# A change to a kernel

A Trainium2 kernel in raw Bass. Each change is traced through the code before it is run; then its result is given, and at the end why.

## The inputs

From the reference program:

~~~python
D_MODEL = 1024
BATCH = 1
SEQ = 1024
DEPTH = 1
DEC_BATCH = 8
DEC_SEQ = 4
PAST_LEN = 4096
PAGE_SIZE = 128
N_HEADS = 8
HEAD_DIM = 64
N_KV_HEADS = 2
N_IDX_HEADS = 4
IDX_DIM = 64
CONV_DIM = 512
CONV_WIDTH = 3
D_FF = 2816
N_META = 16
TOPK_MAX = 256
TOPK_FRACTION = 4
Q_BLOCK = 128
ROPE_THETA = 500000.0
ROPE_FRACTION = 4
NORM_EPS = 1e-6
kernel_name = "dsa_shortconv_gated_hybrid_step"
_drawn_inputs = setup_inputs
def setup_inputs(seed: int = 0) -> dict:
    key = jax.random.key(seed)
    ks = jax.random.split(key, 24)
    n_pages = PAST_LEN // PAGE_SIZE
    n_used = DEC_BATCH * n_pages
    n_pool = n_used + n_used // 4
    f32 = jnp.float32
    nrm = lambda k, shp, s: jax.random.normal(k, shp, f32) * s
    page_table = jax.random.permutation(ks[0], n_pool)[:n_used].reshape(DEC_BATCH, n_pages).astype(jnp.int32)
    return {
        "x_prompt": nrm(ks[1], (BATCH, SEQ, D_MODEL), 1.0),
        "x_sample": nrm(ks[2], (DEC_BATCH, DEC_SEQ, D_MODEL), 1.0),
        "cache_k": nrm(ks[3], (DEPTH, n_pool, PAGE_SIZE, N_KV_HEADS, HEAD_DIM), 1.0),
        "cache_v": nrm(ks[4], (DEPTH, n_pool, PAGE_SIZE, N_KV_HEADS, HEAD_DIM), 1.0),
        "cache_kidx": nrm(ks[5], (DEPTH, n_pool, PAGE_SIZE, IDX_DIM), 1.0),
        "state_conv": nrm(ks[6], (DEPTH, DEC_BATCH, CONV_WIDTH - 1, CONV_DIM), 1.0),
        "state_ffn_conv": nrm(ks[7], (DEPTH, DEC_BATCH, CONV_WIDTH - 1, D_FF), 1.0),
        "page_table": page_table,
        "meta_tokens": nrm(ks[8], (N_META, D_MODEL), 1.0),
        "w_in": nrm(ks[9], (DEPTH, D_MODEL, _proj_width()), D_MODEL ** -0.5),
        "w_pa": nrm(ks[10], (DEPTH, N_HEADS * HEAD_DIM, D_MODEL), (N_HEADS * HEAD_DIM) ** -0.5),
        "w_pb": nrm(ks[11], (DEPTH, CONV_DIM, D_MODEL), CONV_DIM ** -0.5),
        "w_o": nrm(ks[12], (DEPTH, D_MODEL, D_MODEL), D_MODEL ** -0.5),
        "conv_w": nrm(ks[13], (DEPTH, CONV_WIDTH, CONV_DIM), CONV_WIDTH ** -0.5),
        "norm1": 1.0 + nrm(ks[14], (DEPTH, D_MODEL), 0.01),
        "norm2": 1.0 + nrm(ks[15], (DEPTH, D_MODEL), 0.01),
        "ffn_up": nrm(ks[16], (DEPTH, D_MODEL, 2 * D_FF), D_MODEL ** -0.5),
        "ffn_conv_w": nrm(ks[17], (DEPTH, CONV_WIDTH, D_FF), CONV_WIDTH ** -0.5),
        "ffn_down": nrm(ks[18], (DEPTH, D_FF, D_MODEL), D_FF ** -0.5),
        "norm_final": 1.0 + nrm(ks[19], (D_MODEL,), 0.01),
    }
def setup_inputs(seed=0):
    import zlib
    import numpy as np
    out = dict(_drawn_inputs(seed))
    spreads = {}
    factors = {'norm1': 4.08,
     'norm2': 32.346,
     'norm_final': 32.218,
     'cache_k': 4.153,
     'cache_v': 4.668,
     'cache_kidx': 4.337}
    for name, (base, spread) in spreads.items():
        noise = np.random.default_rng([zlib.crc32(name.encode()), seed]).standard_normal(out[name].shape)
        drawn = base * np.exp(spread * noise) if base else spread * noise
        out[name] = __import__('jax').numpy.asarray(drawn.astype(out[name].dtype))
    for name, factor in factors.items():
        out[name] = (out[name] * factor).astype(out[name].dtype)
    return out
~~~

## The kernel

This version passes the check below. Parts that the changes do not touch are left out, as marked.

~~~python
import numpy as np
import concourse.bass as bass
from concourse import mybir
from collections import namedtuple
from contextlib import ExitStack
F32 = mybir.dt.float32
F32R = mybir.dt.float32r
BF16 = mybir.dt.bfloat16
U8 = mybir.dt.uint8
I32 = mybir.dt.int32
U32 = mybir.dt.uint32
ACT = mybir.ActivationFunctionType
# ... lines 13 to 15 left out
SEQ = 1024
META = 16
TP = SEQ + META
NB, DS = 8, 4
NS = NB * DS
PAST, PAGE = 4096, 128
# ... lines 22 to 25 left out
TW = 3 * CH
KB = D // 128
H, HD, NKV, G = 8, 64, 2, 4
NIH = 4
# ... lines 30 to 36 left out
NEG = -3.0e38
BIG = 1.0e30
QC, KC, VC, QIC, KIC, WIC = 0, 512, 640, 768, 1024, 1088
CBC, CCC, CXC, GAC, GBC = 1092, 1604, 2116, 2628, 3652
PW = 4676
NT = 9
ROWS = [128] * 8 + [TOK - 1024]
QROWS = [128] * 8 + [TP - 1024]
NK = [min(128 * (i + 1), TP) for i in range(NT)]
# ... lines 46 to 52 left out
MOFF = []
# ... lines 54 to 58 left out
SQ = PAST // 4
# ... lines 60 to 65 left out
NGA = PAST // GATHER
PPG = GATHER // PAGE
GRP = 512
NGRP = PAST // GRP
# ... lines 70 to 77 left out
class Map:
    R0 = BASE
    R1 = R0 + KB * TW * 4
    W = R1 + 2 * KB * TW * 4
    C = W + 9 * 4096
# ... lines 83 to 87 left out
        self.nc, self.at, self.end = nc, at, end
# ... lines 89 to 112 left out
def after(eng, sem, n):
    if isinstance(n, int):
        if n > 0:
            eng.wait_ge(sem, n)
    else:
        eng.wait_ge(sem, n)
def chunks(n, size=512):
    return [(a, min(size, n - a)) for a in range(0, n, size)]
# ... lines 121 to 134 left out
        self.rows = c("gather_rows", [128, NB * NGA], U32)
# ... lines 136 to 159 left out
    def flat(self, bank, n, rows=128):
        return self.ps[:].rearrange("p b c -> p (b c)")[0:rows, 512 * bank:512 * bank + n]
def tri(ap):
    return ap.rearrange("p (c n) -> p c n", c=3)
def split_product(pe, core, out_set, kblocks, wh, wl, bh, bl, rows=128, before=None):
    last = None
# ... lines 166 to 176 left out
    half = HD // 8
# ... lines 178 to 226 left out
    rows = [r2(f"x_rows{s}", [128, D]) for s in range(3)]
# ... lines 228 to 241 left out
        ins = core.i
# ... lines 243 to 351 left out
        last = pe.matmul(core.flat(7, 16, ROWS[t])[:, t:t + 1], total[:, 128 * t:128 * t + ROWS[t]],
                         core.c["ones"][:, 0:1], start=True, stop=True)
# ... lines 354 to 359 left out
def norm_stage(nc, core, which, name, ahead, total=None):
# ... lines 361 to 365 left out
    diagonal, scaled, hi, lo_even, lo_odd = sem("diagonal"), sem("scaled"), sem("hi"), sem("lo_even"), sem("lo_odd")
# ... lines 367 to 419 left out
    def __init__(self, core, sem, free, start=0):
        self.core, self.free, self.start = core, free, start
# ... lines 422 to 426 left out
        for (a, b, m), src in pieces:
            dst = self.core.wr[slot][:, a:b].rearrange("p (k m) -> p k m", m=m)
            sp.dma_start(dst, src).then_inc(self.arrived[slot], 16)
    def hi(self, act, n, slot, arrived, used, width=1024):
        act.wait_ge(self.arrived[slot], arrived)
        after(act, used, self.free(n))
        act.activation(self.core.wh[slot][:, 0:width], self.core.wr[slot][:, 0:width], ACT.Copy)\
            .then_inc(self.hi_done, 1)
    def lo(self, eng, n, slot, width=1024):
# ... lines 436 to 439 left out
        core = self.core
# ... lines 441 to 451 left out
        for n, (_, pieces) in enumerate(self.loads):
# ... lines 453 to 455 left out
    def hi(self, act, n):
        if n < len(self.loads):
            self.w.hi(act, n, n, 16 * len(self.loads[n][1]), None, self.loads[n][0])
# ... lines 459 to 506 left out
        self.mask = c("mask", [128, MW], BF16)
        self.smask = c("sample_mask", [128, SSW], BF16)
        self.qs = c("q_samples", [128, NB, 32])
        self.vh = c("v_hi", [128, NT, 128], F32R)
        self.vl = c("v_lo", [128, NT, 128], F32R)
# ... lines 512 to 515 left out
        self.row = [d(f"row{u}", [128, TW + 2]) for u in range(6)]
# ... lines 517 to 531 left out
        self.raw = [self.raw_qkv[:, u, 0:TW] for u in range(2 + G)]
# ... lines 533 to 540 left out
        self.kqh, self.kql = ([t[:, u, 0:TW] for u in range(1 + G)] for t in (self.kq_hi, self.kq_lo))
# ... lines 542 to 547 left out
        qb = QB0 + i
# ... lines 549 to 553 left out
        at = [Map.W + 3 * 4096 + size * x for x in range(12)]
# ... lines 555 to 557 left out
        self.core = core
        self.src = core.i["cache_kidx"].rearrange("a n (s q) d -> (a n s) (q d)", q=RUN)
# ... lines 560 to 566 left out
        at = (4 * sg + b4) * NGA + q
# ... lines 568 to 574 left out
    raw = [nc.alloc_sbuf_tensor_at(f"raw{u}", [128, TW], F32, offset=Map.R0 + 3 * 4320 + u * 4320) for u in range(3)]
# ... lines 576 to 579 left out
    kqh = [r(f"index_hi{u}", [128, TW], F32R) for u in range(2)]
    kql = [r(f"index_lo{u}", [128, TW], F32R) for u in range(2)]
# ... lines 582 to 589 left out
        scored, relued, summed, masked = sem("scored"), sem("relued"), sem("summed"), sem("masked")
        swapped, hi, lo, doubled = sem("swapped"), sem("hi"), sem("lo"), sem("doubled")
# ... lines 592 to 763 left out
def sample_index_stage(nc, core, hd, ahead):
# ... lines 765 to 772 left out
    with ExitStack() as ctx:
# ... lines 774 to 787 left out
        with nc.Block() as block:
            @block.sync
            def _(sp):
                n, at = QROWS[NT - 1], SOFF[NT - 1]
                for c in range(PACK):
                    for twice in range(2):
                        row = NS * c + n * twice
# ... lines 795 to 798 left out
            def _(pool):
# ... lines 800 to 809 left out
            def _(pe):
# ... lines 811 to 841 left out
            def _(act):
# ... lines 843 to 854 left out
            def _(dve):
                dve.memset(hd.ss[0:96, SQ:SSW], NEG)
                for rnd in range(rounds + 1):
# ... lines 858 to 861 left out
                    if rnd and rnd % 2 == 0:
                        q = rnd // 2 - 1
                        dve.wait_ge(summed, q + 1)
                        dst = hd.ss[32 * q:32 * q + 32, 0:SQ].rearrange("t (p j a) -> t a j p", j=pairs, a=2)
                        sums = core.flat(6, 1024)[32 * q:32 * q + 32, :].rearrange("t (a j p) -> t a j p", a=2, j=pairs)
# ... lines 867 to 872 left out
class Search:
    LINKS = 5 + NSEL - 2
    def __init__(self, core, hd, dve, own, counted, folded):
        self.core, self.hd, self.dve = core, hd, dve
        self.own, self.counted, self.folded = own, counted, folded
        self.at = 0
    def link(self, ins):
        ins.then_inc(self.own, 1)
        self.at = self.at + 1
    def sync(self):
        self.dve.wait_ge(self.own, self.at)
    def count(self, value, nth):
        hd = self.hd
        for x, i in enumerate([NSEL - 1, NSEL - 2, *range(NSEL - 2)]):
# ... lines 887 to 891 left out
            ins = self.dve.tensor_scalar(hd.junk[x % 2][:, 0:part.shape[1]], part, value(i), None,
# ... lines 893 to 898 left out
        hd, last = self.hd, NSEL - 2
# ... lines 900 to 905 left out
        hd, dve = self.hd, self.dve
# ... lines 907 to 929 left out
        hd = self.hd
# ... lines 931 to 934 left out
        hd = self.hd
# ... lines 936 to 946 left out
def gate_stage(nc, core, hd, w):
# ... lines 948 to 961 left out
    with ExitStack() as ctx:
        sem = Sems(nc, ctx, "gt")
        ready, free_a, free_d = sem("acc_ready"), sem("acc_free_a"), sem("acc_free_d")
        own, counted, folded = sem("own"), sem("counted"), sem("folded")
# ... lines 966 to 976 left out
        stored, zeroed, hi, v_hi = sem("stored"), sem("zeroed"), sem("hi"), sem("v_hi")
# ... lines 978 to 982 left out
        first = [CCC, CXC, CBC]
# ... lines 984 to 989 left out
        def masks(dve, find, turn):
# ... lines 991 to 1004 left out
            def places(i):
# ... lines 1006 to 1009 left out
                width = hd.part(i).shape[1]
# ... lines 1011 to 1014 left out
            for i in MASKS:
                part, kth = hd.part(i), kthf[:, i:i + 1]
                e, s = places(i)
                width = part.shape[1]
# ... lines 1019 to 1037 left out
        with nc.Block() as block:
            @block.sync
            def _(sp):
# ... lines 1041 to 1052 left out
                for m in range(2 + G):
# ... lines 1054 to 1058 left out
                    dst = core.wr[n % 3][:].rearrange("p (k v d) -> p k v d", k=KB, v=NKV)
# ... lines 1060 to 1090 left out
            def _(pe):
# ... lines 1092 to 1127 left out
                def rotate(u):
                    src, dst = of_rope(u)
# ... lines 1130 to 1181 left out
            def _(act):
# ... lines 1183 to 1193 left out
                with act.Fori(0, pairs) as i:
                    for part in range(6):
# ... lines 1196 to 1205 left out
                        row = act.snap(2 * i + jj)
# ... lines 1207 to 1214 left out
                def scale(x):
# ... lines 1216 to 1227 left out
                for m in range(third):
# ... lines 1229 to 1234 left out
                    act.mul(tri(hd.raw[m]), core.acc(n % 2), 1.0 if m < 2 else SM).then_inc(free_a, 1)
# ... lines 1236 to 1253 left out
                for u in range(1 + G):
                    act.wait_ge(*((roped, u + 1) if u < G else (roped_last, 1)))
                    act.activation(hd.kqh[u][:], of_rope(u)[0], ACT.Copy, scale=1.0 if u else -1.0).then_inc(hi, 1)
                    if u == 2:
                        scale(7)
                        act.wait_ge(short_stored, 16 * PACK * (G // 2))
                        for rows, tiles in v_parts:
                            ins = act.activation(hd.vh[rows, tiles, :], hd.v[rows, tiles, :], ACT.Copy)
                        ins.then_inc(v_hi, 1)
            @block.gpsimd
            def _(pool):
# ... lines 1265 to 1287 left out
                pool.memset(hd.mask[:, 0:MOFF[QB0]], 0.0).then_inc(causal, 1)
# ... lines 1289 to 1294 left out
                for x in range(1 + G):
# ... lines 1296 to 1298 left out
                    if x < G:
                        pool.wait_ge(sined, x + 1)
                        pool.wait_ge(cosined, x + 1)
                        pool.tensor_tensor(head, head, hd.sined[:], ALU.add).then_inc(roped, 1)
# ... lines 1303 to 1311 left out
            def _(dve):
                find = Search(core, hd, dve, own, counted, folded)
                find.start()
                steps = 1
# ... lines 1316 to 1369 left out
                def low(u):
                    dve.wait_ge(hi, u + 1)
# ... lines 1372 to 1385 left out
                dve.tensor_tensor(head, head, hd.sined[:], ALU.add).then_inc(roped_last, 1)
# ... lines 1387 to 1390 left out
                for v in range(NKV):
                    half = slice(64 * v, 64 * v + 64)
                    for g in range(G):
                        at = 16 * v + 4 * g
                        dve.tensor_copy(hd.qs[half, :, at:at + 4],
                                        hd.raw_qkv[half, 2 + g, TP:TOK].rearrange("p (b t) -> p b t", t=DS))
def attention_stage(nc, core, hd, ahead, block):
# ... lines 1398 to 1407 stand in the diff
    inv = behind("inverse_sums_wide", [128, G, NKV, 64])
    last_q = [behind(f"last_queries{x}", [128, G, 16], F32R) for x in range(2)]
    r0 = At(nc, Map.R0, Map.R0 + G * TW * 4)
    r2 = At(nc, Map.R2, Map.R2 + 4 * TW * 4 + 4 * TP)
# ... lines 1412 to 1419 left out
    got.append(r1("gathered_kv7", [128, RUN * 128]))
    freed = At(nc, (Map.C + 4 * CONSTS["cos"][0] + 31) // 32 * 32, Map.C + 4 * CONST_W)
    pt_at = freed.at
    kt = freed("keys_turned", [128, 4, GRP])
    pt = [nc.alloc_sbuf_tensor_at(f"sample_probs_turned{x}", [128, 4, 128], F32, offset=pt_at + 2048 * x) for x in range(2)]
    def turned_buffers(name, at, size, tiles, n):
# ... lines 1426 to 1435 stand in the diff
    EXP, PARTS_E = 25, 4
# ... lines 1437 to 1443 stand in the diff
    inverted, spread, normed, packed, own = (
        sem("inverted"), sem("spread"), sem("normed"), sem("packed"), sem("own"))
    padded, split_hi, split_lo = sem("padded"), sem("split_hi"), sem("split_lo")
    gathered = [sem(f"gathered{x}") for x in range(8)]
    keys_turned, kt_a, kt_d, s_logits, s_kept = (
        sem("keys_turned"), sem("kt_a"), sem("kt_d"), sem("sample_logits"), sem("sample_kept"))
    topped, s_exped, s_summed, s_inverted = (
        sem("sample_topped"), sem("sample_exped"), sem("sample_summed"), sem("sample_inverted"))
# ... lines 1452 to 1477 stand in the diff
        src = core.flat(4, len(heads) * len(tiles) * n, rows)\
# ... lines 1479 to 1490 stand in the diff
    for t in range(STEPS):
        upto = [int(2 * ITEMS * sum(weight[:x]) / sum(weight) + 1e-6) for x in (t, t + 1)]
        order = place_order[len(pieces(max(t - 1, 0)))]
        per_place = [sum(1 for x in range(upto[1] - upto[0]) if order[x % PARTS] == part) for part in range(PARTS)]
        for part in range(PARTS):
            due.append(due[-1] + per_place[part])
# ... lines 1497 to 1504 stand in the diff
    def diagonal(sg, v):
        p = slice(64 * v, 64 * v + 64)
        src = core.flat(6, 128)[p, :].rearrange("p (b v g t) -> p v g b t", b=4, v=NKV, g=G)[:, v]
        a = TP + 16 * sg
        return raw[p, :, a:a + 16].rearrange("p g (b t) -> p g b t", t=DS), src
    @block.sync
    def _(sp):
        sp.wait_ge(valued, FREED)
        ahead.fetch(sp)
    @block.tensor
    def _(pe):
# ... lines 1516 to 1522 stand in the diff
                    last = pe.transpose(core.flat(4, 512, rows)[:, a:a + n],
                                        probs[2 * (s % 2) + v][0:n, 128 * k:128 * k + rows], ident[0:n, 0:n])
# ... lines 1525 to 1542 stand in the diff
            n = rows_of(s)
            p_hi, p_lo, _ = buffers_of(s)
# ... lines 1545 to 1568 stand in the diff
            last.then_inc(spread, 1)
        def sample_item(y):
            sg, x = divmod(y, ITEMS)
            if x == 0:
                after(pe, s_result, sg)
# ... lines 1574 to 1580 left out
            elif x < 25:
                r, what = divmod(x - 1, 3)
                done = 2 * (NGRP * sg + r)
                if what < 2:
                    m = 8 * sg + r // 2
                    if what == 0:
                        pe.wait_ge(s_kept, (NGRP + 1) * sg + r + 1)
# ... lines 1588 to 1608 left out
            elif VT0 <= x < ITEMS - 1:
# ... lines 1610 to 1622 left out
                else:
                    out = core.flat(7, 128)
                    pe.wait_ge(p_copied, done + 1)
                    if grp < NGRP:
# ... lines 1627 to 1629 left out
                        for s in range(4):
                            for b4 in range(4):
                                last = pe.matmul(out[32 * b4:32 * b4 + 32, :], pt[grp % 2][:, s, 32 * b4:32 * b4 + 32],
                                                 got[4 * (m % 2) + b4][:, half(grp, s)],
# ... lines 1634 to 1636 left out
                    last.then_inc(s_valued, 1)
            elif x == ITEMS - 1:
                pe.wait_ge(o_copied, sg + 1)
                pe.transpose(core.flat(6, 128), o_sb[:], ident).then_inc(o_turned, 1)
        for t in range(STEPS + 2):
# ... lines 1642 to 1649 stand in the diff
                score(t)
            if t == STEPS + 1:
                spread_inverses(NT - 1, 2)
# ... lines 1653 to 1664 left out
    def _(act):
        def high(s, x):
            act.wait_ge(t_copied, count[s] + x + 1)
# ... lines 1668 to 1685 stand in the diff
            if 0 < x < 25:
                r, what = divmod(x - 1, 3)
                if what < 2:
                    act.wait_ge(keys_turned, 2 * (NGRP * sg + r) + what + 1)
                    act.wait_ge(s_logits, (NGRP + 1) * sg + r + 1)
                    act.activation(kt[:, 2 * what, :], core.flat(6, 512), ACT.Copy).then_inc(kt_a, 1)
            elif EXP <= x < EXP + PARTS_E:
# ... lines 1693 to 1697 left out
            elif VT0 <= x < ITEMS - 1:
                grp, what = divmod(x - VT0, 2)
                done = (NGRP + 1) * sg + grp
                if what == 0:
                    act.wait_ge(p_turned, done + 1)
                    if grp >= 2:
                        act.wait_ge(s_valued, done - 1)
# ... lines 1705 to 1709 left out
                elif grp == NGRP:
                    act.wait_ge(s_valued, done + 1)
                    act.wait_ge(s_inverted, sg + 1)
                    after(act, o_turned, sg)
                    act.activation(o_sb[:], core.flat(7, 128), ACT.Copy, scale=sinv[:, sg:sg + 1]).then_inc(o_copied, 1)
            elif x == ITEMS - 1:
                act.wait_ge(o_turned, sg + 1)
                for v in range(NKV):
                    dst, src = diagonal(sg, v)
                    ins = act.activation(dst, src, ACT.Copy)
                ins.then_inc(s_result, 1)
        act.activation(last_q[0][:], hd.kq_hi[:, 1:1 + G, 128 * LASTQ:TP], ACT.Copy).then_inc(packed, 1)
        for t in range(STEPS + 2):
            s = t - 1
            if 0 <= s < STEPS:
                high(s, 0)
# ... lines 1726 to 1737 stand in the diff
                evict(t - 2)
            for x in range(1, PARTS - 1):
                if 0 <= s < STEPS and x < len(pieces(s)):
                    high(s, x)
                if x == 1 and t >= 2 and late(t - 2):
                    evict(t - 2)
                for y in items(t, x + 1):
                    sample_item(y)
# ... lines 1746 to 1762 stand in the diff
    def _(pool):
        def gather(m, b4):
            sg, y = divmod(m, 8)
# ... lines 1766 to 1771 left out
        def gathers(y):
# ... lines 1773 to 1775 left out
            if 0 < x < 25 and what == 1 and r % 2:
                m = 8 * sg + r // 2 + 2
                pool.wait_ge(keys_turned, 2 * (NGRP * sg + r) + 2)
                for b4 in range(4):
                    gather(m, b4)
            if VT0 <= x and half_of == 1 and grp < NGRP and grp % 2 and 8 * sg + grp // 2 + 6 < 16:
                m = 8 * sg + 4 + grp // 2 + 2
                pool.wait_ge(s_valued, (NGRP + 1) * sg + grp + 1)
# ... lines 1784 to 1787 left out
                gather(m, b4)
        pool.memset(raw[:, :, TOK:TW], 0.0).then_inc(padded, 1)
        for t in range(STEPS + 2):
# ... lines 1791 to 1799 stand in the diff
            pool.wait_ge(gathered[slot], 16 * 8)
    @block.vector
    def _(dve):
        def copy(s, x):
            dve.wait_ge(turned, count[s] + x + 1)
            after(dve, valued, max(s - 1, 0))
            src, _, _, p_raw = piece(s, x)
            dve.tensor_copy(p_raw, src).then_inc(t_copied, 1)
        def low(s, x):
            dve.wait_ge(hi, count[s] + x + 1)
            _, p_hi, p_lo, p_raw = piece(s, x)
            dve.tensor_tensor(p_lo, p_raw, p_hi.bitcast(F32), ALU.subtract).then_inc(lo, 1)
# ... lines 1812 to 1820 stand in the diff
            dve.tensor_copy(inv[0:n, 0:heads, :, :], one_over[0:n, mine].rearrange("p (g v) -> p g v", v=NKV)
                            .unsqueeze(3).broadcast_to([n, heads, NKV, 64])).then_inc(inverted, 1)
        def norm(b, bank):
            n = rows_of(end_of(b)) if b else QROWS[LASTQ]
            dve.wait_ge(spread, b + 1)
            dve.wait_ge(evicted, end_of(b) + 1)
            mine = raw[:, :, columns(b)]
            dve.tensor_tensor(mine, mine, core.flat(bank, G * n).rearrange("p (g q) -> p g q", g=G), ALU.mult)\
                .then_inc(normed, 1)
        def sample_item(y):
            sg, x = divmod(y, ITEMS)
            if x == 0:
                dve.wait_ge(s_logits, (NGRP + 1) * sg + 1)
                dve.tensor_scalar(sp_[:, PAST:PAST + NS], core.flat(6, NS), 1.0, NEG, ALU.mult, ALU.max,
                                  accum_out=tops[:, NGRP:NGRP + 1]).then_inc(s_kept, 1)
            elif x < 25:
                r, what = divmod(x - 1, 3)
                if what < 2:
                    dve.wait_ge(keys_turned, 2 * (NGRP * sg + r) + what + 1)
                    dve.wait_ge(s_logits, (NGRP + 1) * sg + r + 1)
                    dve.tensor_copy(kt[:, 2 * what + 1, :], core.flat(7, 512)).then_inc(kt_d, 1)
                else:
                    dve.wait_ge(s_logits, (NGRP + 1) * sg + r + 2)
                    dve.tensor_scalar(sp_[:, GRP * r:GRP * r + GRP], core.flat(6, 512), 1.0, NEG, ALU.mult, ALU.max,
                                      accum_out=tops[:, r:r + 1]).then_inc(s_kept, 1)
            elif x == EXP:
                dve.wait_ge(s_kept, (NGRP + 1) * (sg + 1))
                dve.tensor_reduce(stop_[:, sg:sg + 1], tops[:], AX.X, ALU.max, negate=True).then_inc(topped, 1)
            elif x == VT0:
                dve.wait_ge(s_exped, PARTS_E * (sg + 1))
                dve.tensor_reduce(ssum[:, sg:sg + 1], ssum4[:, PARTS_E * sg:PARTS_E * (sg + 1)], AX.X, ALU.add)\
# ... lines 1852 to 1854 left out
        last_cols = slice(128 * LASTQ, TP)
        dve.tensor_copy(last_q[1][:], hd.kq_lo[:, 1:1 + G, last_cols]).then_inc(packed, 1)
        for t in range(STEPS + 2):
# ... lines 1858 to 1879 stand in the diff
                if 0 <= s < STEPS and x < len(pieces(s)):
                    copy(s, x)
                if 0 <= s < STEPS and x - 1 < len(pieces(s)):
# ... lines 1883 to 1885 left out
            if 0 <= s < STEPS and len(pieces(s)) == PARTS - 1:
                low(s, PARTS - 2)
            if block_ended(t, 1) >= 0:
                invert(block_ended(t, 1))
            if SPLIT < t <= SPLIT + G:
                g = t - SPLIT - 1
                dve.wait_ge(split_hi, g + 1)
                dve.tensor_tensor(core.rl[:, g, EARLY], raw[:, g, EARLY], core.rh[:, g, EARLY].bitcast(F32),
                                  ALU.subtract).then_inc(split_lo, 1)
            if t == STEPS + 1:
                dve.wait_ge(split_hi, G + 1)
# ... lines 1897 to 1907 stand in the diff
    sa = [r2(f"sig_a_in{s}", [128, TW]) for s in range(2)]
    mb = [r2(f"mix_b_in{s}", [128, TW]) for s in range(2)]
    part = [r2(f"gated{s}", [128, TW]) for s in range(2)]
    mixed = [r2(f"mixed{s}", [128, TW]) for s in range(2)]
    EARLY = 5
# ... lines 1913 to 1916 left out
        at = g2 if k < EARLY else g1
# ... lines 1918 to 1934 left out
    rows = [last2(f"y_rows{x}", [128, D]) for x in range(5)]
# ... lines 1936 to 1971 left out
    def _(sp):
# ... lines 1973 to 1980 left out
        sp.wait_ge(attention.s_valued, attention.sample_values)
        fetch_d(1, 1)
        for n in range(3, loads):
            if n < PA:
                sp.wait_ge(wm.lo_done, n - 2)
                for (parts, cols, m), src in pa_pieces(core, n):
                    dst = core.wr[n % 3][parts, cols].rearrange("p (g m) -> p g m", m=m)
                    sp.dma_start(dst, src).then_inc(wm.arrived[n % 3], 16)
# ... lines 1989 to 1998 left out
        def later(p, first=False, last=False):
# ... lines 2000 to 2017 left out
        later(0, first=True)
        with sp.Fori(1, L) as p_:
            later(p_)
        later(L, last=True)
# ... lines 2022 to 2034 left out
        for x in range(5):
            sp.wait_ge(stored[x], 16 * sum(parts[x::5]))
        sp.wait_ge(states_stored, 32)
    @block.tensor
    def _(pe):
        pe.wait_ge(attention.split_lo, attention.splits)
        for t in range(2 * KB):
            if t < KB:
# ... lines 2043 to 2045 left out
                split_product(pe, core, t % 2, G,
                              lambda k: core.wh[n % 3][:, 256 * k + at:256 * k + at + 128],
                              lambda k: core.wl[n % 3][:, 256 * k + at:256 * k + at + 128],
                              lambda k: core.rh[:, k, :], lambda k: core.rl[:, k, :]).then_inc(ready, 1)
            else:
# ... lines 2051 to 2053 left out
                wm.product(pe, n, n % 3, t % 2,
                           before=(lambda k: pe.wait_ge(mix_lo, k + 1)) if t == KB else None).then_inc(ready, 1)
# ... lines 2056 to 2067 left out
        def project(slot, done, before=None):
            split_product(pe, core, slot, KB,
                          lambda k: core.wh[slot][:, 128 * k:128 * k + 128],
                          lambda k: core.wl[slot][:, 128 * k:128 * k + 128],
                          lambda k: gh[k][:], lambda k: gl[k][:], before=before).then_inc(done, 1)
# ... lines 2073 to 2154 left out
    def _(act):
# ... lines 2156 to 2272 left out
    def _(pool):
# ... lines 2274 to 2344 left out
    def _(dve):
# ... lines 2346 to 2402 left out
        def convolve(j):
            us = u[:, TP:TOK].rearrange("p (b t) -> p b t", t=DS)
            new = p[:, 2 + TP:2 + TOK].rearrange("p (b t) -> p b t", t=DS)
            first = isinstance(j, int) and j == 0
# ... lines 2407 to 2410 left out
            row = states[:, bass.ds(j, 1), :]
# ... lines 2412 to 2425 left out
        def add(p_, before=None):
# ... lines 2427 to 2459 left out
        add(L, before=lambda k: add_up(k, y_sq, y_total))
# ... lines 2461 to 2484 left out
def program(nc, ins, outs):
    core = Core(nc, ins, outs)
    core.hd = Heads(nc)
    hd = core.hd
    def first():
        ix = index_ahead(nc, core)
        gt = gate_ahead(nc, core)
        core.index_keys = IndexKeys(nc, core, hd)
# ... lines 2493 to 2503 left out
def kernel(x_prompt, x_sample, cache_k, cache_v, cache_kidx, state_conv, state_ffn_conv, page_table,
# ... lines 2505 to 2514 left out
    ins = {name: nc.dram_tensor(f"in_{name}", list(a.shape), I32 if name == "page_table" else F32,
# ... lines 2516 to 2521 left out
~~~

## The check

Each version is built for the chip and then run in the instruction-level simulator with its race detector on. The run must end, and the outputs must be finite and agree with the reference within bounds. A version can fail by a data race, a semaphore race, a deadlock, NaN or inf, wrong values, a read of memory that it has not written, or a refusal by the build. The simulator fills memory that was never written with NaN and refuses most reads of bytes that still belong to an earlier tile.

## Change 1, to the kernel above

~~~diff
--- before.py
+++ after.py
@@ -1398,10 +1398,15 @@
     core.rh = nc.alloc_sbuf_tensor_at("attention_hi", [128, G, TW], F32R, offset=Map.R0)
     core.rl = nc.alloc_sbuf_tensor_at("attention_lo", [128, G, TW], F32R, offset=Map.R0 + G * TW * 4)
     raw = nc.alloc_sbuf_tensor_at("attention", [128, G, TW], F32, offset=Map.R0 + G * TW * 4)
-    LASTQ, STEPS = NT - 1, 1 + G * (NT - 1)
+    LASTQ, SHORT = NT - 1, 2
+    steps = [(LASTQ, (0,))] + [(qb, (g,)) for qb in range(LASTQ - 1, SHORT - 1, -1) for g in range(G)]
+    steps += [(1, (0, 1)), (1, (2, 3)), (0, tuple(range(G)))]
+    STEPS, LONG = len(steps), 1 + G * (LASTQ - SHORT)
+    before = [sum(len(heads) for _, heads in steps[:x]) for x in range(STEPS + 1)]
+    PAIRS = before[STEPS]
     r1 = At(nc, Map.R1, Map.R1 + 22528)
     probs = [r1(f"probs{x}", [128, TP]) for x in range(4)]
-    top, sums, one_over = (r1(name, [128, 2 * STEPS]) for name in ("row_min", "sums", "inverse_sums"))
+    top, sums, one_over = (r1(name, [128, 2 * PAIRS]) for name in ("row_min", "sums", "inverse_sums"))
     tops, stop_, ssum4, ssum, sinv = (r1(n, [128, w]) for n, w in (
         ("sample_maxima", NGRP + 1), ("sample_top", 2), ("sample_part_sums", 8), ("sample_sums", 2), ("sample_inverse", 2)))
     behind = At(nc, Map.R1 + 22528 + 2 * (1 + G) * 4320, Map.W)
@@ -1426,10 +1431,9 @@
         shape = [128, tiles, NKV, n]
         return [tuple(nc.alloc_sbuf_tensor_at(f"{name}{what}{x}", shape, kind, offset=at + size * (2 * x + half))
                       for what, half, kind in (("_hi", 0, F32R), ("_lo", 1, F32R), ("", 1, F32))) for x in range(2)]
-    SHORT = 2
     last_buffers = turned_buffers("last_turned", Map.W, 9216, NT, G * 16)
     buffers = turned_buffers("probs_turned", Map.W, 9216, NT - 1, 128)
-    short_buffers = turned_buffers("short_turned", Map.C - 8192, 2048, SHORT, 128)
+    short_buffers = turned_buffers("short_turned", Map.C - 16384, 4096, G, 128)
     keys = core.i["cache_k"].rearrange("a n (s q) v d -> (a n s) (q v d)", q=RUN)
     values_ = core.i["cache_v"].rearrange("a n (s q) v d -> (a n s) (q v d)", q=RUN)
     ident, place = core.c["ident"], core.place[:]
@@ -1437,7 +1441,7 @@
     VT0 = EXP + PARTS_E + 1
     ITEMS = VT0 + 2 * (NGRP + 1) + 1
     PARTS = 5
-    FREED = 1 + G * (LASTQ - SHORT)
+    FREED = LONG
     sem = Sems(nc, None, "at")
     logits, masked, exped, turned, t_copied = sem("logits"), sem("masked"), sem("exped"), sem("turned"), sem("t_copied")
     hi, lo, valued, evicted = sem("hi"), sem("lo"), sem("valued"), sem("evicted")
@@ -1452,26 +1456,33 @@
     p_turned, p_copied, s_valued, o_copied, o_turned, s_result = (
         sem("p_turned"), sem("p_copied"), sem("s_valued"), sem("o_copied"), sem("o_turned"), sem("s_result"))
     def block_of(s):
-        return LASTQ if s == 0 else LASTQ - 1 - (s - 1) // G
+        return steps[s][0]
     def rows_of(s):
         return G * QROWS[LASTQ] if s == 0 else 128
     def end_of(b):
-        return G * b
+        return max(x for x, (qb, _) in enumerate(steps) if qb == LASTQ - b)
+    def width_of(s):
+        return NK[steps[s][0]] * len(steps[s][1])
+    def stats(s):
+        qb, heads = steps[s]
+        return [(m, slice(NK[qb] * m, NK[qb] * m + NK[qb]), 2 * (before[s] + m)) for m in range(len(heads))]
+    def values_bank(m):
+        return (5, 3)[m // 2]
     def first_bank(s, v):
         return (5 if s == 0 else 2) * v
     def pieces(s):
         qb = block_of(s)
         if qb == LASTQ:
             return [((0,), range(8), 128), ((1,), range(8), 128), ((0, 1), range(8, 9), QROWS[LASTQ])]
-        if qb < 2:
-            return [((0, 1), range(qb + 1), 128)]
+        if qb < SHORT:
+            return [((v,), range(G), 128) for v in range(NKV)]
         runs = [range(0, qb + 1)] if qb < 4 else [range(0, 4), range(4, qb + 1)]
         return [((v,), run, 128) for v in range(NKV) for run in runs]
     count = [0]
     for s in range(STEPS):
         count.append(count[-1] + len(pieces(s)))
     def buffers_of(s):
-        return (last_buffers if s == 0 else buffers if block_of(s) >= SHORT else short_buffers)[s % 2]
+        return (last_buffers if s == 0 else buffers if s < LONG else short_buffers)[s % 2]
     def piece(s, x):
         heads, tiles, rows = pieces(s)[x]
         n, v = rows_of(s), slice(heads[0], heads[-1] + 1)
@@ -1479,12 +1490,13 @@
             .rearrange("p (k v n) -> p k v n", v=len(heads), n=n)
         return (src, *(t[0:rows, tiles[0]:tiles[-1] + 1, v, :] for t in buffers_of(s)))
     def block_ended(t, lag):
-        return (t - lag) // G if 0 <= t - lag < STEPS and (t - lag) % G == 0 else -1
+        ends = [end_of(b) for b in range(NT)]
+        return ends.index(t - lag) if t - lag in ends else -1
     def columns(b):
         qb = LASTQ - b
         return slice(128 * qb, 128 * qb + QROWS[qb])
-    weight = [3.6 - 0.15 * block_of(t) for t in range(STEPS)]
-    FIRST_ITEM, LAST_ITEM = 2, 31
+    weight = [3.6 - 0.15 * qb for qb, _ in steps]
+    FIRST_ITEM, LAST_ITEM = 2, STEPS - 1
     weight = [w if FIRST_ITEM <= t < LAST_ITEM else 0 for t, w in enumerate(weight)]
     place_order = {1: (0, 2, 1, 3, 4), 2: (2, 0, 1, 3, 4), 3: (3, 1, 4, 0, 2), 4: (3, 4, 1, 0, 2)}
     due = [0]
@@ -1497,8 +1509,9 @@
     def items(t, part):
         at = PARTS * t + part
         return range(due[at], due[at + 1]) if t < STEPS else range(0)
-    SPLIT = STEPS - 4
-    EARLY, NEXT, OWN = slice(128 * SHORT, TP), slice(128, 128 * SHORT), slice(TP, TW)
+    SPLIT = STEPS - G - 1
+    EARLY, NEXT, OWN = slice(128 * (SHORT + 1), TP), slice(128 * SHORT, 128 * (SHORT + 1)), slice(TP, TW)
+    SECOND = slice(128, 128 * SHORT)
     def half(r, s):
         a = 128 * (4 * (r % 2) + s)
         return slice(a, a + 128)
@@ -1516,7 +1529,7 @@
         def turn(s, x):
             heads, tiles, rows = pieces(s)[x]
             n, a = rows_of(s), 0
-            pe.wait_ge(exped, 2 * s + heads[-1] + 1)
+            pe.wait_ge(exped, 2 * before[s + 1] - NKV + heads[-1] + 1)
             after(pe, t_copied, count[s] + x)
             for k in tiles:
                 for v in heads:
@@ -1525,18 +1538,21 @@
                     a += n
             last.then_inc(turned, 1)
         def score(s):
-            qb = block_of(s)
+            qb, heads = steps[s]
             n, q = rows_of(s), slice(128 * qb, 128 * qb + QROWS[qb])
-            after(pe, masked, 2 * s)
+            after(pe, masked, 2 * before[s])
             if s == 0:
                 pe.wait_ge(packed, 2)
-            for a, width in chunks(NK[qb]):
-                for x, (half, ks) in enumerate(((0, hd.kqh), (0, hd.kql), (1, hd.kqh))):
-                    for v in range(NKV):
-                        p = slice(64 * v, 64 * v + 64)
-                        mine = last_q[half][p, :, :].rearrange("p g q -> p (g q)") if s == 0 else                                 (hd.kqh, hd.kql)[half][1 + (s - 1) % G][p, q]
-                        last = pe.matmul(core.flat(first_bank(s, v), NK[qb], n)[:, a:a + width], mine,
-                                         ks[0][p, a:a + width], start=(x == 0), stop=(x == 2))
+            for m, g in enumerate(heads):
+                for a, width in chunks(NK[qb]):
+                    at = NK[qb] * m + a
+                    for x, (half, ks) in enumerate(((0, hd.kqh), (0, hd.kql), (1, hd.kqh))):
+                        for v in range(NKV):
+                            p = slice(64 * v, 64 * v + 64)
+                            mine = last_q[half][p, :, :].rearrange("p g q -> p (g q)") if s == 0 else \
+                                (hd.kqh, hd.kql)[half][1 + g][p, q]
+                            last = pe.matmul(core.flat(first_bank(s, v), width_of(s), n)[:, at:at + width], mine,
+                                             ks[0][p, a:a + width], start=(x == 0), stop=(x == 2))
             last.then_inc(logits, 1)
         def values(s, part):
             qb = block_of(s)
@@ -1545,24 +1561,27 @@
             if part == 0:
                 pe.wait_ge(lo, count[s + 1])
                 after(pe, evicted, s)
-                if s and (s - 1) % G == 0:
+                if s <= LONG and s and (s - 1) % G == 0:
                     pe.wait_ge(normed, (s - 1) // G + 1)
-            cut = qb + 1 if qb < 2 else (qb + 1) // 2
-            for k in range(cut) if part == 0 else range(cut, qb + 1):
-                rows = min(128, NK[qb] - 128 * k)
-                for x, (a, b) in enumerate(((hd.vh, p_hi), (hd.vh, p_lo), (hd.vl, p_hi))):
-                    last = pe.matmul(core.flat(5, NKV * n).rearrange("p (v n) -> p v n", v=NKV),
-                                     a[0:rows, k, :], b[0:rows, k, :, :], start=(k == 0 and x == 0),
-                                     stop=(k == qb and x == 2))
-                if k == qb:
-                    last.then_inc(valued, 1)
+            cut = qb + 1 if qb < SHORT else (qb + 1) // 2
+            tiles = range(cut) if part == 0 else range(cut, qb + 1)
+            for m in range(len(steps[s][1])):
+                out = core.flat(values_bank(m) , 512)[:, NKV * n * (m % 2):NKV * n * (m % 2 + 1)]
+                for k in tiles:
+                    rows, tile = min(128, NK[qb] - 128 * k), (qb + 1) * m + k
+                    for x, (a, b) in enumerate(((hd.vh, p_hi), (hd.vh, p_lo), (hd.vl, p_hi))):
+                        last = pe.matmul(out.rearrange("p (v n) -> p v n", v=NKV),
+                                         a[0:rows, k, :], b[0:rows, tile, :, :], start=(k == 0 and x == 0),
+                                         stop=(k == qb and x == 2))
+            if qb in tiles:
+                last.then_inc(valued, 1)
         def spread_inverses(b, bank):
             n = rows_of(end_of(b))
             pe.wait_ge(inverted, b + 1)
             if bank == 5:
                 pe.wait_ge(evicted, end_of(b) + 1)
             else:
-                pe.wait_ge(masked, 2 * STEPS)
+                pe.wait_ge(masked, 2 * PAIRS)
             for g in range(G if b else 1):
                 last = pe.transpose(core.flat(bank, 512)[:, n * g:n * g + n],
                                     inv[0:n, g, :, :].rearrange("p v d -> p (v d)"), ident[0:n, 0:n])
@@ -1642,8 +1661,10 @@
             s = t - 1
             if 0 <= s < STEPS:
                 turn(s, 0)
-                if block_ended(t, 3) >= 0:
+                if 0 <= block_ended(t, 3) < NT - SHORT:
                     spread_inverses(block_ended(t, 3), 5)
+            if t == STEPS:
+                spread_inverses(NT - SHORT, 1)
             for y in items(t, 0):
                 sample_item(y)
             if t < STEPS:
@@ -1668,18 +1689,21 @@
             _, p_hi, _, p_raw = piece(s, x)
             act.activation(p_hi, p_raw, ACT.Copy).then_inc(hi, 1)
         def late(s):
-            return block_of(s) >= 2
+            return block_of(s) >= SHORT
         def evict(s):
             qb, n = block_of(s), rows_of(s)
             act.wait_ge(valued, s + 1)
+            heads = steps[s][1]
             for v in range(NKV):
                 p = slice(64 * v, 64 * v + 64)
-                src = core.flat(5, NKV * n)[p, n * v:n * v + n]
-                if s == 0:
-                    dst, src = raw[p, :, columns(0)], src.rearrange("p (g q) -> p g q", g=G)
-                else:
-                    dst = raw[p, (s - 1) % G, 128 * qb:128 * qb + n]
-                ins = act.activation(dst, src, ACT.Copy)
+                for m in range(0, len(heads), 2):
+                    some = heads[m:m + 2]
+                    src = core.flat(values_bank(m), NKV * n * len(some))[p, :].rearrange("p (m v n) -> p m v n", v=NKV, n=n)
+                    if s == 0:
+                        dst, src = raw[p, :, columns(0)], src[:, 0, v, :].rearrange("p (g q) -> p g q", g=G)
+                    else:
+                        dst, src = raw[p, some[0]:some[-1] + 1, 128 * qb:128 * qb + n], src[:, :, v, :]
+                    ins = act.activation(dst, src, ACT.Copy)
             ins.then_inc(evicted, 1)
         def sample_item(y):
             sg, x = divmod(y, ITEMS)
@@ -1726,12 +1750,13 @@
             for y in items(t, 0):
                 sample_item(y)
             if t < STEPS:
-                n, k = rows_of(t), NK[block_of(t)]
-                for v in range(NKV):
-                    row, x = probs[2 * (t % 2) + v][0:n, 0:k], 2 * t + v
-                    act.wait_ge(masked, x + 1)
-                    act.activation(row, row, ACT.Exp, scale=-1.0, bias=top[0:n, x:x + 1],
-                                   accum_out=sums[0:n, x:x + 1]).then_inc(exped, 1)
+                n = rows_of(t)
+                for _, cols, first in stats(t):
+                    for v in range(NKV):
+                        row, x = probs[2 * (t % 2) + v][0:n, cols], first + v
+                        act.wait_ge(masked, x + 1)
+                        act.activation(row, row, ACT.Exp, scale=-1.0, bias=top[0:n, x:x + 1],
+                                       accum_out=sums[0:n, x:x + 1]).then_inc(exped, 1)
             for y in items(t, 1):
                 sample_item(y)
             if t >= 2 and not late(t - 2):
@@ -1746,17 +1771,20 @@
             if SPLIT <= t < SPLIT + G:
                 g = t - SPLIT
                 if g == 0:
-                    act.wait_ge(normed, NT - SHORT)
-                else:
-                    ahead.hi(act, g - 1)
+                    act.wait_ge(normed, NT - SHORT - 1)
+                elif g > 1:
+                    ahead.hi(act, g - 2)
                 act.activation(core.rh[:, g, EARLY], raw[:, g, EARLY], ACT.Copy).then_inc(split_hi, 1)
             if t == STEPS:
-                act.wait_ge(normed, NT - 1)
+                ahead.hi(act, 2)
+                act.wait_ge(normed, NT - SHORT)
                 act.wait_ge(s_valued, 2 * (NGRP + 1))
                 act.wait_ge(s_result, 2)
                 act.wait_ge(padded, 1)
                 act.activation(core.rh[:, :, NEXT], raw[:, :, NEXT], ACT.Copy)
                 act.activation(core.rh[:, :, OWN], raw[:, :, OWN], ACT.Copy).then_inc(split_hi, 1)
+        act.wait_ge(normed, NT - 1)
+        act.activation(core.rh[:, :, SECOND], raw[:, :, SECOND], ACT.Copy).then_inc(split_hi, 1)
         act.wait_ge(normed, NT)
         act.activation(core.rh[:, :, 0:128], raw[:, :, 0:128], ACT.Copy).then_inc(split_hi, 1)
     @block.gpsimd
@@ -1791,9 +1819,9 @@
             for x in range(PARTS):
                 for y in items(t, x):
                     gathers(y)
+        pool.wait_ge(valued, STEPS - 1)
         ahead.lo(pool, 0)
-        pool.wait_ge(valued, STEPS)
-        pool.wait_ge(split_lo, G + 2)
+        pool.wait_ge(split_lo, G + 3)
         for n in range(1, 3):
             ahead.lo(pool, n)
         for slot in range(8):
@@ -1812,9 +1840,9 @@
         def invert(b):
             s = end_of(b)
             n = rows_of(s)
-            first, heads = (0, 1) if b == 0 else (2 * (s - G + 1), G)
+            first, heads = (0, 1) if b == 0 else (2 * (1 + G * (b - 1)), G)
             mine = slice(first, first + NKV * heads)
-            dve.wait_ge(exped, 2 * s + 2)
+            dve.wait_ge(exped, 2 * before[s + 1])
             dve.reciprocal(one_over[0:n, mine], sums[0:n, mine]).then_inc(own, 1)
             dve.wait_ge(own, b + 1)
             after(dve, spread, b)
@@ -1858,22 +1886,23 @@
             s = t - 1
             if 0 <= s < STEPS:
                 copy(s, 0)
-                if block_ended(t, 3) >= 0:
+                if 0 <= block_ended(t, 3) < NT - SHORT:
                     norm(block_ended(t, 3), 5)
             for y in items(t, 0):
                 sample_item(y)
             if t < STEPS:
                 qb = block_of(t)
-                n, k = rows_of(t), NK[qb]
+                n = rows_of(t)
                 dve.wait_ge(logits, t + 1)
                 if t >= 2:
                     dve.wait_ge(turned, count[t - 1])
-                for v in range(NKV):
-                    x = 2 * t + v
-                    dve.tensor_tensor_reduce(out=probs[2 * (t % 2) + v][0:n, 0:k],
-                                             in0=core.flat(first_bank(t, v), k, n),
-                                             in1=hd.mask[0:n, MOFF[qb]:MOFF[qb] + k], scale=1.0, scalar=-NEG,
-                                             op0=ALU.add, op1=ALU.min, accum_out=top[0:n, x:x + 1]).then_inc(masked, 1)
+                for _, cols, first in stats(t):
+                    for v in range(NKV):
+                        x = first + v
+                        dve.tensor_tensor_reduce(out=probs[2 * (t % 2) + v][0:n, cols],
+                                                 in0=core.flat(first_bank(t, v), width_of(t), n)[:, cols],
+                                                 in1=hd.mask[0:n, MOFF[qb]:MOFF[qb] + NK[qb]], scale=1.0, scalar=-NEG,
+                                                 op0=ALU.add, op1=ALU.min, accum_out=top[0:n, x:x + 1]).then_inc(masked, 1)
             for y in items(t, 1):
                 sample_item(y)
             for x in range(1, PARTS - 1):
@@ -1897,11 +1926,13 @@
                 for at in (NEXT, OWN):
                     ins = dve.tensor_tensor(core.rl[:, :, at], raw[:, :, at], core.rh[:, :, at].bitcast(F32), ALU.subtract)
                 ins.then_inc(split_lo, 1)
+        norm(NT - SHORT, 1)
         norm(NT - 1, 2)
-        dve.wait_ge(split_hi, G + 2)
-        dve.tensor_tensor(core.rl[:, :, 0:128], raw[:, :, 0:128], core.rh[:, :, 0:128].bitcast(F32), ALU.subtract)\
-            .then_inc(split_lo, 1)
-    return Handover(split_lo, G + 2, s_valued, 2 * (NGRP + 1), s_result, 2)
+        for x, at in enumerate((SECOND, slice(0, 128))):
+            dve.wait_ge(split_hi, G + 2 + x)
+            dve.tensor_tensor(core.rl[:, :, at], raw[:, :, at], core.rh[:, :, at].bitcast(F32), ALU.subtract)\
+                .then_inc(split_lo, 1)
+    return Handover(split_lo, G + 3, s_valued, 2 * (NGRP + 1), s_result, 2)
 Handover = namedtuple("Handover", "split_lo splits s_valued sample_values s_result sample_results")
 def mix_and_ffn_stage(nc, core, wm, block, attention):
     r2 = At(nc, Map.R2, Map.END)
~~~

### Trace

1. Inventory of the diff.
- `steps` table: STEPS 33→28, LONG=25, PAIRS=33. `top/sums/one_over` have 66 columns, as before.
- `short_buffers`: 4 x 4096 bytes from Map.C-16384. FREED=LONG=25.
- `end_of`, `stats`, `values_bank` (5 or 3), `pieces`, `buffers_of`, `block_ended`: rewritten.
- `weight`, LAST_ITEM=27: the sample items move. SPLIT=23; EARLY starts at 384, NEXT is 256..384, SECOND is 128..256.
- PE: `turn`, `score`, `values`, a bank 1 spread at t==STEPS.
- ACT: `evict`, exp, `ahead.hi(act, g-2)`, `hi(2)` at t=28, two late splits.
- Pool: the wait on `valued` 27 comes before `lo(0)`; split_lo G+3.
- DVE: `invert`, mask loop, `norm(7,1)`, two tail subtracts, Handover G+3.

2. Table values. Step 0 is block 8, steps 1..24 are blocks 7..2, 25 and 26 are block 1, 27 is block 0. before = 0..25, then 27, 29, 33. `stats(25)` gives x=50,52 and `stats(26)` gives 54,56. `invert(7)` reads from 2*(1+24)=50, width 8. `invert(8)` reads 58..65. The columns agree with the writers.

3. Does packing two heads into one bank break accumulation? `score(25)` writes bank 0 (v=0) and bank 2 (v=1), at=0 then 256. The three products of m=0 finish before the `start` of m=1. The Trainium skill's PSUM page says a first matmul clears bits, not data, over its bank, so the finished sums survive. `values` likewise finishes all k for m before m+1, because cut=qb+1 in part 0. In part 1 `tiles` is empty and `last` is never touched. Sound.

4. Short buffers. Step 26 takes W+20480..28672; steps 25 and 27 take W+28672..36864. Step 23 (block 2, odd) held W+18432..21504 and W+27648..30720. `copy(25)` waits `valued` 24, so step 23 has been read. `copy(26)` waits 25 and `copy(27)` waits 26. If wr, wh, wl fill nine 4096-byte slots in that order (layout not printed), `hi(2)` lands on step 26's bytes. On ACT, `evict(26)` at t=28 has already waited `valued` 27. Pool waits 27 before `lo(0)`. Ordered.

5. Bank 1 spread. `spread_inverses(7, 1)` waits inverted 8 and masked 66. Short scores use banks 0 and 2 only. `norm(7,1)` waits spread 8 and evicted 27. `invert(8)` on DVE at t=28 waits spread 8, which PE gives at t=28. No cycle. `values(25)` waits normed 7; spread 6 is at PE t=27 and norm 6 at DVE t=27. Closed by the `s <= LONG` branch.

6. Split counts. split_hi reaches 4, 5, 6, 7; DVE waits G+1, then G+2 and G+3. EARLY needs blocks 8..3, so normed 6; norm(5) runs at t=20+3=23. Satisfiable at ACT t=23.

7. Now the moved `ahead.hi`. SPLIT=23, so g=2 falls at t=25 and ACT executes `ahead.hi(act, 0)` there. That is `act.wait_ge(self.arrived[slot], arrived)`. The load is issued by `sp.wait_ge(valued, FREED)` then `ahead.fetch(sp)`, so ACT at the end of t=25 stands until `valued` reaches 25, that is, until `values(24, ...)` has finished. Before the change this came at t=30 with the same 25, a slack of several trips.

8. At which PE trip does `values(24)` run? The call is in left-out lines, but printed waits bound it. `values(s)` for s=end_of(b)+1 waits `normed` b+1. That norm needs `spread_inverses(b, 5)`, issued by PE at t=end_of(b)+3. If `values(s)` came at t=s+1=end_of(b)+2, PE would block ahead of its own spread. So values(s) is at t>=s+2, and `evict(t - 2)` on ACT fits t=s+2. Hence `values(24)` is in PE trip 26.

9. What must PE pass in trip 26? `turn(25,0)` waits exped 2*27-2+1=53; ACT issued exps up to 54 in t=25 before blocking. `score(26)` waits masked 54, given by DVE t=25. `values(24,0)` waits evicted 24; `evict(23)` was in ACT t=25. All of these pass.

10. Sample items of trip 26. ITEMS=30+18+1=49, so 98 items. Weights t=2..24 sum to 7.65+10.8+11.4+12+12.6+13.2=67.65; t=25 and 26 add 3.45 each, total 74.55. upto(25)=88, upto(26)=int(93.46)=93, upto(27)=98. Five items fall in t=26, one per place: 93 at part 0, 94 at part 1, 95..97 after.

11. Item 93: sg=1, x=44, grp 7, what 0. Item 94: grp 7, what 1. PE item 94 executes `pe.wait_ge(p_copied, done + 1)`. The copy into `pt` belongs to ACT's what==0 item (it waits p_turned and, for reuse of `pt`, `s_valued`), so this count comes from ACT's item 93. That is in `items(26, 0)` on ACT, behind the standing `ahead.hi(act, 0)` of t=25.

12. Does PE finish `values(24, 1)` before item 94? For block 2, cut=3//2=1, so `valued` is incremented only in part 1 (tiles 1, 2). The PE lines after `score` are left out. ACT and DVE both place `items(t, 1)` straight after exp/mask and before the x loop. ACT evicts long steps only after `high(s, 1)`, and short ones, whose values end in part 0, ahead of the loop. A PE order with part 1 inside the loop matches this. Then PE waits on ACT (p_copied), ACT on the DMA (arrived), SP on PE (`valued` 25): a closed cycle. Only an unusual PE order, with both value parts ahead of item 94, would escape it.

13. Other new overlap: `core.rh` covers the Map.R0 range that `r0` allocates. If sample probabilities lie there (not printed), row 0 reaches group 2 at t=23. ACT's last item is then 83, grp 2 what 0, which waits that group's p_turned. Row 1 at t=24 ends with item 87, grp 4. Both fit; no race follows from printed lines.

14. Weighing. Arithmetic, banks and buffer reuse hold. The fault met first would be the cycle of steps 7 to 12, independent of timing. The unseen PE order is the one uncertainty. The forecast is a deadlock.

Verdict before the run: it deadlocks (chance of passing: 27 in 100).

### Result

The version failed with a data race.

~~~text
RaceCondition: Single-core race (core 0)
WRITE(attention_hi_4960) without proper synchronization with prior op WRITE(gathered_kv0_4979) that updates at_gathered0 to 128, but this WRITE only waited on at_gathered0 >= 112 since its last clear or decrement (16 increments before that are not counted). The prior op is SDMA packets on SWDGE queue 0 (qPoolDynamic) engines 0,1,2,3,4,5,6,7,8,9,10,11,12,13,14,15 (#88 on engine 0).
Prior Instruction I-8126 :  PL DMACopy out=[dt.float32@gathered_kv0_4979_set:[[1024, 128], [1, 1024]]] in=[dt.float32@in_cache_v_set:[[1024, 5120], [1, 1024]], dt.uint32@gather_rows_56_set+18:[[32, 128], [1, 1]], R[Pool_last_index_8124]] queue=qPoolDynamic mode=Copy oob_is_err=True cce_op=AluOpType.bypass single_packet=False ant_dge_precooked=False  update:S[at_gathered0]+=16
Current Instruction I-7819 : ACT Activation wait:S[at_normed]>=6 out=[dt.float32r@attention_hi_4960_set+384:[[4296, 128], [1, 656]]] in=[dt.float32@attention_4962_set+384:[[4296, 128], [1, 656]], 0, 1, 0] func=ActivationFunctionType.Copy  update:S[at_split_hi]++1
~~~

## Trying a fix

The message's ACT write is group 0 of `core.rh`, columns from 384, after `normed` 6: the split at t=SPLIT=23. The prior op is the eighth fill of `gathered_kv0` (128 = 8*16), hence m=14, issued from item 82; ACT is only known to follow seven fills (112). PE reads that fill for sg 1, groups 4 and 5, items 88 and 90, both in t=25. Step 13 considered only sample probabilities. `SPLIT = STEPS - G - 1` set it off. Formerly the first split, at t=29, followed ACT item 93, whose `s_valued` wait was 15. A repair by moving the split must start no earlier than t=25; this one also waits for `s_valued` 15 there. Starting at 25 also keeps groups 1 to 3 behind ACT's last item, and `ahead.hi(act, 0)` moves to t=27, beyond the doubt of steps 7 to 12.

~~~diff
--- before.py
+++ after.py
@@ -1510,5 +1510,5 @@
         at = PARTS * t + part
         return range(due[at], due[at + 1]) if t < STEPS else range(0)
-    SPLIT = STEPS - G - 1
+    SPLIT = STEPS - G + 1
     EARLY, NEXT, OWN = slice(128 * (SHORT + 1), TP), slice(128 * SHORT, 128 * (SHORT + 1)), slice(TP, TW)
     SECOND = slice(128, 128 * SHORT)
@@ -1773,4 +1773,5 @@
                 if g == 0:
                     act.wait_ge(normed, NT - SHORT - 1)
+                    act.wait_ge(s_valued, NGRP + 1 + 6)
                 elif g > 1:
                     ahead.hi(act, g - 2)
~~~

Item 90 raises `s_valued` to 15 after PE has read the last fill of slots 0 to 3, so the wait orders both the gather and the reads. Its `p_copied` comes from ACT item 89, ahead of the split, so no cycle forms. Splits run at t=25 to 28 and the DVE halves at 26 to 29, inside the loops; `split_hi` still reaches 4 before the block at t=STEPS. The risk is a second fault in the unprinted weight slots or short buffers. Chance of passing: 75 in 100.

The patched version passed the check.

The run confirms the forecast: both hunks together pass, though no run tested either alone, and the patched version was not run on a chip. The patch cures the fault, and the wait for `s_valued` 15 is no larger than slot 0's last read needs. It gives up two trips of the early split and of the first two `ahead.hi` calls. Groups 1 to 3 come after group 0 on ACT, so the same wait covers them. The try's sentence that `SPLIT = STEPS - G - 1` set the race off names only part of it. The old `STEPS - 4` would now give t=24, still ahead of item 90 in t=25. The shorter step table and the moved items belong to the cause too. Whether steps 7 to 12 would deadlock stays open.

## Why change 1 failed

The Trainium skill's DMA page says that only the full count shows that a DMA's data has landed. Apart from that, a writer that reuses the bytes must follow their last read. Before the change ACT's own `pt` reuse wait protected these lines. A chip could be harmed too (not run): the gather could overwrite the high part, or the copy could destroy values that PE still needs.

The trace in hindsight. Step 13 went wrong. It noticed that `core.rh` covers the range of `r0`, then asked only about sample probabilities and ended "no race follows from printed lines". The `got` buffers were never asked about, although `gathered_kv7` comes from `r1` and `r0` spans exactly G * TW * 4 bytes, room for four gathers of 4096. The line that places `gathered_kv0` is left out, and only the message shows that it shares bytes with `core.rh`; once that is suspected, the item numbers already used lead to the race. Step 14's "buffer reuse hold" is false for the same reason: step 4 had checked only the turned-probability buffers and the weight slots. Its claim that the cycle would be the fault met first is false as well. Step 6 tested only that `normed` 6 could be reached, not what the former, later placement had ordered.

The deadlock of steps 7 to 12 rests on a PE order that no printed line shows, and no run shows it. Even if real, it begins at t=25, after the raced write at t=23. The patched version runs `ahead.hi(act, 0)` at t=27, past PE's trip 26, so that cycle is absent there.

To carry over. When a write into reused memory moves to an earlier trip, list every earlier tenant of those bytes, DMA destinations included, and check that the waits the writer has passed, directly or through a chain, prove each tenant's last landing and last read. One wait on the reader's count proves both where the reader itself waited for the landing.
